# A change to a kernel

A Trainium2 kernel in raw Bass. Each change is traced through the code before it is run; then its result is given, and at the end why.

## The inputs

From the reference program:

~~~python
D_MODEL = 1024
BATCH = 1
SEQ = 2048
DEPTH = 1
N_MIXERS = 3
NORM_EPS = 1e-6
RW_HEAD = 64
RW_HEADS = D_MODEL // RW_HEAD
RW_WIDTH = RW_HEADS * RW_HEAD
RW_DECAY_RANK = 64
RW_AAA_RANK = 64
RW_VRES_RANK = 32
RW_GN_EPS = 64e-5
SSD_EXPAND = 2
SSD_WIDTH = SSD_EXPAND * D_MODEL
SSD_HEAD = 64
SSD_HEADS = SSD_WIDTH // SSD_HEAD
SSD_GROUPS = 8
SSD_STATE = 128
SSD_CONV = 4
SSD_CHUNK = 128
SSD_CONV_DIM = SSD_WIDTH + 2 * SSD_GROUPS * SSD_STATE
SB_HEAD = 64
SB_HEADS = D_MODEL // SB_HEAD
SB_WIDTH = SB_HEADS * SB_HEAD
SB_BLOCK = 128
SB_SCALE = 1.0 / math.sqrt(SB_HEAD)
MIX_WIDTH = D_MODEL
CONV_WIDTH = MIX_WIDTH // 2
ATTN_HEADS = 8
HEAD_DIM = (MIX_WIDTH - CONV_WIDTH) // ATTN_HEADS
ATTN_WIDTH = ATTN_HEADS * HEAD_DIM
CONV_K = 3
DILATED_CONFIGS = ((128, 1), (512, 4), (2048, 16))
Q_BLOCK = 128
NUM_BUCKETS = 32
MAX_DISTANCE = 1024
EPS = 1e-6
NEG = -1e30
_drawn_inputs = setup_inputs
def setup_inputs(seed=0):
    out = dict(first_inputs(seed))
    for name, value in second_inputs(seed + 1).items():
        if name != "x":
            out[name + "_2"] = value
    return out
def setup_inputs(seed=0):
    import zlib
    import numpy as np
    out = dict(_drawn_inputs(seed))
    spreads = {}
    factors = {'l0_w_up': 4.522,
     'l0_gn_b': 8.0,
     'conv_b_2': 8.0,
     'q_norm_w_2': 8.0,
     'k_norm_w_2': 8.0,
     'rel_bias_2': 3.568}
    for name, (base, spread) in spreads.items():
        noise = np.random.default_rng([zlib.crc32(name.encode()), seed]).standard_normal(out[name].shape)
        drawn = base * np.exp(spread * noise) if base else spread * noise
        out[name] = __import__('jax').numpy.asarray(drawn.astype(out[name].dtype))
    for name, factor in factors.items():
        out[name] = (out[name] * factor).astype(out[name].dtype)
    return out
~~~

## The kernel

This version passes the check below. Parts that the changes do not touch are left out, as marked.

~~~python
import math
from contextlib import ExitStack
import numpy as np
import concourse.bass as bass
from concourse import mybir
F32 = mybir.dt.float32
F16 = mybir.dt.float16
ALU = mybir.AluOpType
ACT = mybir.ActivationFunctionType
AX = mybir.AxisListType
ds = bass.ds
T = 2048
D = 1024
KT = D // 128
HALF = T // 2
HB = HALF // 512
RANK = 64
EPS = 1e-6
VEC_NAMES = ["norm1", "mu_r", "mu_k", "mu_v", "mu_g", "mu_w", "mu_a", "w0", "a0", "k_k", "k_a", "r_k",
             "gn_w", "gn_b", "norm2"]
V = {n: KT * i for i, n in enumerate(VEC_NAMES)}
NVEC = KT * len(VEC_NAMES)
# ... lines 23 to 29 left out
HEADS = 8
DH = 64
OROW = HEADS * (DH + 2)
VROW = HEADS * (DH + 1)
class Semaphores:
    def __init__(self, nc, scope):
        self.nc, self.made = nc, []
        scope.callback(self.clear)
    def new(self, name):
        self.made.append(self.nc.alloc_semaphore(name))
        return self.made[-1]
    def clear(self):
        self.nc.clear_and_free_semaphores(self.made)
        self.nc.all_engine_barrier()
def firm_wait(eng, sem, value, passed):
    eng.wait_ge(sem, value)
    eng.sem_inc(passed, 1)
class Place:
    def __init__(self, eng, sems, per, t, ahead=1, lag=0):
        self.eng, self.sems, self.per, self.t, self.ahead, self.sent = eng, sems, per, t, ahead, {}
# ... lines 50 to 66 left out
    def did(self, ins, name, by=1):
# ... lines 68 to 74 left out
def product_parts(w_hi, w_lo, x_hi, x_lo):
    return ((w_hi, x_hi), (w_hi, x_lo), (w_lo, x_hi))
def norm_phase(nc, name, src, h, gain, rel_bias, onehot, lines, skew, s_skew):
    NB = T // 512
    with ExitStack() as c:
        sems = Semaphores(nc, c)
        sq = [c.enter_context(nc.sbuf_tensor(f"{name}_sq{i}", [128, 512], F32)) for i in range(4)]
        ones = c.enter_context(nc.sbuf_tensor(f"{name}_ones", [128, 128], F32))
        s_ones = sems.new(f"{name}_ones")
        var = c.enter_context(nc.sbuf_tensor(f"{name}_var", [128, T], F32))
        rstd = c.enter_context(nc.sbuf_tensor(f"{name}_rstd", [128, T], F32))
        total = [c.enter_context(nc.psum_tensor(f"{name}_total{i}", [128, 512], F32)) for i in range(NB)]
        loaded = [sems.new(f"{name}_loaded{k}") for k in range(KT)]
        squared = sems.new(f"{name}_squared")
        summed = sems.new(f"{name}_summed")
        meaned = sems.new(f"{name}_meaned")
        rooted = sems.new(f"{name}_rooted")
        inverted = sems.new(f"{name}_inverted")
        rb = c.enter_context(nc.sbuf_tensor(f"{name}_rb", [BUCKETS + 1, HEADS], F32))
        hot = c.enter_context(nc.sbuf_tensor(f"{name}_hot", [BUCKETS + 1, len(DILATIONS), SKEW], F32))
        flat = c.enter_context(nc.sbuf_tensor(f"{name}_flat", [HEADS, len(DILATIONS), SKEW], F32))
        line_ps = [c.enter_context(nc.psum_tensor(f"{name}_line{g}", [128, 512], F32)) for g in range(len(DILATIONS))]
        s_neg, s_bias, s_line, s_flat, s_lines = (sems.new(f"{name}_{n}") for n in ("neg", "bias", "line", "flat",
                                                                                    "lines"))
        block = c.enter_context(nc.Block())
        @block.gpsimd
        def _(pool):
            pool.memset(ones[:], 1.0).then_inc(s_ones, 1)
            pool.memset(rb[:], NEG).then_inc(s_neg, 1)
            pool.wait_ge(s_neg, 1)
            pool.dma_start(rb[0:BUCKETS, :], rel_bias).then_inc(s_bias, 16)
            pool.dma_start(hot[:], onehot).then_inc(s_bias, 16)
            pool.wait_ge(s_flat, len(DILATIONS))
            pool.dma_start(lines.rearrange("(g n) x -> n g x", n=HEADS), flat[:]).then_inc(s_lines, 16)
            pool.wait_ge(s_lines, 16)
            for g in range(len(DILATIONS)):
                heads = slice(g * HEADS, (g + 1) * HEADS)
                pool.dma_start(skew[heads].rearrange("n (p x) -> n p x", x=SKEW),
                               lines[heads].unsqueeze(1).to_broadcast([HEADS, 128, SKEW])).then_inc(s_skew, 16)
        @block.sync
        def _(sp):
            for k in range(KT):
                if src is not None:
                    sp.dma_start(h[:, k, :], src[:, k, :]).then_inc(loaded[k], 16)
        @block.scalar
        def _(act):
            for b in range(NB):
                for k in range(KT):
                    n = b * KT + k
                    if src is not None:
                        act.wait_ge(loaded[k], 16)
                    if n >= 4:
                        act.wait_ge(summed, n - 3)
                    act.activation(sq[n % 4][:], h[:, k, 512 * b:512 * b + 512], ACT.Square).then_inc(squared, 1)
            for b in range(NB):
                act.wait_ge(meaned, b + 1)
                act.activation(rstd[:, 512 * b:512 * b + 512], var[:, 512 * b:512 * b + 512],
                               ACT.Sqrt).then_inc(rooted, 1)
        @block.tensor
        def _(pe):
            pe.wait_ge(s_ones, 1)
            pe.wait_ge(s_bias, 32)
            for g in range(len(DILATIONS)):
                pe.matmul(line_ps[g][0:HEADS, 0:SKEW], rb[:], hot[:, g, :], start=True, stop=True).then_inc(s_line, 1)
            for b in range(NB):
                for k in range(KT):
                    pe.wait_ge(squared, b * KT + k + 1)
                    pe.matmul(total[b][:], ones[:], sq[(b * KT + k) % 4][:],
                              start=k == 0, stop=k == KT - 1).then_inc(summed, 1)
        @block.vector
        def _(dve):
            for g in range(len(DILATIONS)):
                dve.wait_ge(s_line, g + 1)
                dve.tensor_copy(flat[:, g, :], line_ps[g][0:HEADS, 0:SKEW]).then_inc(s_flat, 1)
            for b in range(NB):
                dve.wait_ge(summed, KT * (b + 1))
                dve.tensor_scalar(var[:, 512 * b:512 * b + 512], total[b][:], 1.0 / D, EPS,
                                  ALU.mult, ALU.add).then_inc(meaned, 1)
            for b in range(NB):
                col = slice(512 * b, 512 * b + 512)
                dve.wait_ge(rooted, b + 1)
                dve.reciprocal(var[:, col], rstd[:, col]).then_inc(inverted, 1)
                dve.wait_ge(inverted, b + 1)
# ... lines 158 to 233 stand in the diff
        def sb(n, shape, dt=F32):
            return c.enter_context(nc.sbuf_tensor(f"pj_{n}", shape, dt))
        def sem(n):
            return sems.new(f"pj_{n}")
        QT = T // 4
        x_lo = [sb(f"x_lo{i}", [128, KT, QT], F32R) for i in range(2)]
        x_hi = [sb(f"x_hi{i}", [128, KT, QT], F32R) for i in range(2)]
        x = [sb(f"x{i}", [128, QT]) for i in range(2)]
        w = sb("w", [128, KT, 128])
        w_lo = sb("w_lo", [128, KT, KT, 128], F32R)
        w_hi = sb("w_hi", [128, KT, KT, 128], F32R)
        out_sb = [sb(f"out{i}", [128, QT]) for i in range(2)]
        scaled = sb("scaled", [128, QT])
        ps = [c.enter_context(nc.psum_tensor(f"pj_ps{i}", [128, QT], F32)) for i in range(2)]
        s_diff, s_x, s_x_hi, s_x_lo, s_w_hi, s_w_lo = (sem(n) for n in ("diff", "x", "x_hi", "x_lo", "w_hi", "w_lo"))
        s_w = sem("w")
        s_mm, s_ps_free, s_sig = sem("mm"), sem("ps_free"), sem("sig")
        s_out, s_scaled = [sem(f"out{i}") for i in range(2)], sem("scaled")
        block = c.enter_context(nc.Block())
        w_cols = w_in.rearrange("(k p) n -> p k n", p=128)
# ... lines 254 to 261 left out
        def next_input(q, r, last):
# ... lines 263 to 265 left out
            return k, quarter, q * PER + (KT + r), (q + (r // KT + 1) // 4) * KT + (V["mu_r"] + k)
# ... lines 267 to 271 left out
        def _(pool):
            def difference(k, quarter, n):
                t0 = quarter * QT
                pool.wait_ge(s_x_lo, n)
                pool.tensor_tensor(x[k % 2][:], h[:, k, t0:t0 + QT], h[:, k, t0 + 1:t0 + QT + 1],
                                   ALU.subtract).then_inc(s_diff, 1)
            def body(q, r, last):
                if at := next_input(q, r, last):
                    difference(at[0], at[1], at[2] + 1)
            pool.sem_inc(s_x_lo, 2)
            for k in range(KT):
                difference(k, 0, k + 1)
            blocks(pool, body)
        @block.vector
        def _(dve):
            def mix(k, quarter, n, column):
                i, t0 = quarter % 2, quarter * QT
                dve.wait_ge(s_diff, n + 1)
                dve.scalar_tensor_tensor(x[k % 2][:], x[k % 2][:], vec[:, ds(column, 1)],
                                         h[:, k, t0 + 1:t0 + QT + 1], ALU.mult, ALU.add).then_inc(s_x, 1)
                dve.wait_ge(s_x_hi, n + 1)
                dve.tensor_tensor(x_lo[i][:, k, :], x[k % 2][:], x_hi[i][:, k, :],
                                  ALU.subtract).then_inc(s_x_lo, 1)
            def weights(q, j):
                dve.wait_ge(s_w_hi, q * KT + (j + 1))
                dve.tensor_tensor(w_lo[:, j], w[:], w_hi[:, j], ALU.subtract).then_inc(s_w_lo, 1)
            def body(q, r, last):
# ... lines 299 to 302 left out
                if last:
                    i = r % 2
                    dve.wait_ge(s_sig, r + 1)
                    dve.tensor_tensor(out_sb[i][:], ps[i][:], out_sb[i][:], ALU.mult).then_inc(s_ps_free, 1)
# ... lines 307 to 313 left out
        def _(sp):
            sp.sem_inc(s_mm, 1)
            sp.sem_inc(s_w_lo, 1)
            with sp.Fori(0, 4) as q:
                for j in range(KT):
                    sp.wait_ge(s_w_lo, q * KT + (j + 1))
                    sp.dma_start(w[:], w_cols[:, :, ds(q * D + j * 128, 128)]).then_inc(s_w, 16)
        @block.tensor
        def _(pe):
            def body(q, r, last):
# ... lines 324 to 326 left out
                if r < KT:
                    pe.wait_ge(s_w_lo, q * KT + (j + 2))
                pe.wait_ge(s_ps_free, q * PER + (r + 1))
                for k in range(KT):
                    parts = product_parts(w_hi[:, j, k, :], w_lo[:, j, k, :], x_hi[e][:, k, :], x_lo[e][:, k, :])
                    for m, (wp, xp) in enumerate(parts):
                        mm = pe.matmul(ps[i][:], wp, xp, start=k == 0 and m == 0,
                                       stop=k == KT - 1 and m == len(parts) - 1)
                mm.then_inc(s_mm, 1)
            blocks(pe, body)
        @block.scalar
        def _(act):
            def high(k, quarter, n, _):
                act.wait_ge(s_x, n + 1)
                act.copy(x_hi[quarter % 2][:, k, :], x[k % 2][:]).then_inc(s_x_hi, 1)
            def weights(q, j):
                act.wait_ge(s_w, q * (16 * KT) + (16 * j + 16))
                act.copy(w_hi[:, j], w[:]).then_inc(s_w_hi, 1)
            def body(q, r, last):
# ... lines 346 to 350 left out
                act.wait_ge(s_mm, n + 2)
                act.wait_ge(s_out[i], q * (8 * PER) + (16 * (r // 2) + 16))
                if last:
                    act.activation(out_sb[i][:], ps[i][:], ACT.Sigmoid).then_inc(s_sig, 1)
                elif q == 1:
                    act.wait_ge(s_scaled, 16 * r)
                    act.copy(out_sb[i][:], ps[i][:])
                    act.activation(scaled[:], ps[i][:], ACT.Copy,
                                   scale=vec[:, V["k_k"] + r % KT:V["k_k"] + r % KT + 1]).then_inc(s_ps_free, 1)
# ... lines 360 to 378 left out
def rwkv_low_rank(nc, h, vec, w_in, w_up, a_up, proj):
    with ExitStack() as c:
        sems = Semaphores(nc, c)
        def sb(n, shape, dt=F32):
            return c.enter_context(nc.sbuf_tensor(f"lr_{n}", shape, dt))
        def sem(n):
            return sems.new(f"lr_{n}")
# ... lines 386 to 391 left out
        ps = [c.enter_context(nc.psum_tensor(f"lr_ps{i}", [128, HALF], F32)) for i in range(2)]
        s_diff, s_xs, s_mm, s_ps_free, s_small = (sem(n) for n in ("diff", "xs", "mm", "ps_free", "small"))
        s_out = [sem(f"out{i}") for i in range(2)]
        block = c.enter_context(nc.Block())
        w_cols = w_in.rearrange("(k p) n -> p k n", p=128)
        proj_rows = proj.rearrange("q (j p) t -> q p j t", p=128)
        @block.gpsimd
        def _(pool):
            for r in range(2):
                for hv in range(2):
                    for k in range(KT):
                        n = (2 * r + hv) * KT + k
                        if n >= 2:
                            pool.wait_ge(s_xs, n - 1)
                        pool.tensor_tensor(diff[n % 2][:], h[:, k, hv * HALF:hv * HALF + HALF],
                                           h[:, k, hv * HALF + 1:hv * HALF + HALF + 1],
                                           ALU.subtract).then_inc(s_diff, 1)
        @block.vector
        def _(dve):
            for r in range(2):
                for hv in range(2):
                    if r > 0:
                        dve.wait_ge(s_mm, hv + 1)
                    for k in range(KT):
                        n = (2 * r + hv) * KT + k
                        m = V["mu_w"] + r * KT + k
                        dve.wait_ge(s_diff, n + 1)
                        dve.scalar_tensor_tensor(xs[hv][:, k, :], diff[n % 2][:], vec[:, m:m + 1],
                                                 h[:, k, hv * HALF + 1:hv * HALF + HALF + 1],
                                                 ALU.mult, ALU.add).then_inc(s_xs, 1)
        @block.sync
        def _(sp):
            sp.dma_start(lo_w[:], w_cols[:, :, 4 * D:4 * D + 2 * RANK]).then_inc(s_small, 16)
            sp.dma_start(up[0][:], w_up).then_inc(s_small, 16)
            sp.dma_start(up[1][:], a_up).then_inc(s_small, 16)
# ... lines 427 to 526 left out
        self.eng, self.sems, self.per, self.t = eng, sems, per, t
# ... lines 528 to 534 left out
    def did(self, ins, name, by=1):
        ins.then_inc(self.sems[name], by)
def rwkv_recurrence(nc, proj, yT, vec, consts, gn_row):
    with ExitStack() as c:
        sems = Semaphores(nc, c)
        def sb(n, shape, dt=F32):
            return c.enter_context(nc.sbuf_tensor(f"rw_{n}", shape, dt))
# ... lines 542 to 552 left out
        sq, am, bt, kt, rk, bv = (sb(n, tile) for n in ("sq", "am", "bt", "kt", "rk", "bv"))
# ... lines 554 to 599 left out
        block = c.enter_context(nc.Block())
        p_view = proj.rearrange("q (j p) t -> q p j t", p=128)
        y_view = yT.rearrange("(j p) t -> p j t", p=128)
        TILES = T // 128
# ... lines 604 to 1177 left out
def output_projection(nc, name, src, y, w_out, residual, dst):
    per = dict(w0=16, w1=16, w_hi=2, w_lo=2, res0=32, res1=32, out0=32, out1=32, mm=4, sum=4)
    with ExitStack() as c:
        sems = Semaphores(nc, c)
        def sb(n, shape, dt=F32):
            return c.enter_context(nc.sbuf_tensor(f"{name}_{n}", shape, dt))
        S = {n: sems.new(f"{name}_{n}") for n in per}
        s_y = [sems.new(f"{name}_y{k}") for k in range(4)]
        s_y_hi, s_y_lo = sems.new(f"{name}_y_hi"), sems.new(f"{name}_y_lo")
        y_hi, y_lo = (sb(n, [128, KT, T], F32R) for n in ("y_hi", "y_lo"))
        w = [sb(f"w{i}", [128, KT, 128]) for i in range(2)]
        w_hi = [sb(f"w_hi{i}", [128, KT, 128], F32R) for i in range(2)]
        w_lo = [sb(f"w_lo{i}", [128, KT, 128], F32R) for i in range(2)]
        res = [sb(f"res{i}", [128, HALF]) for i in range(2)]
        out = [sb(f"out{i}", [128, HALF]) for i in range(2)]
        ps = [c.enter_context(nc.psum_tensor(f"{name}_ps{i}", [128, HALF], F32)) for i in range(2)]
        block = c.enter_context(nc.Block())
        w_cols = w_out.rearrange("(k p) n -> p k n", p=128)
        res_v = residual.rearrange("(j p) t -> j p t", p=128)
        dst_v = dst.rearrange("(j p) t -> j p t", p=128)
# ... lines 1198 to 1204 left out
        def part(dram, c2, i, hv):
# ... lines 1206 to 1219 left out
        def _(sp):
# ... lines 1221 to 1237 left out
            for n in range(LOADED):
                if n >= 4:
                    sp.wait_ge(s_y_lo, n - 3)
                sp.dma_start(stage[n % 4][:], src[128 * (n // 2):128 * (n // 2) + 128,
                                                  HALF * (n % 2):HALF * (n % 2) + HALF]).then_inc(s_y[n % 4], 16)
            sp.wait_ge(s_y_lo, LOADED)
# ... lines 1244 to 1247 left out
        def _(act):
# ... lines 1249 to 1251 left out
            def store(at, c2, i):
                for hv in range(2):
                    at.need("sum", 2 * i + hv + 1)
                    at.did(act.dma_start(part(dst_v, c2, i, hv), out[hv][:]), f"out{hv}", 16)
            for n in range(2 * KT):
                if n < LOADED:
                    act.wait_ge(s_y[n % 4], 16 * (n // 4 + 1))
                act.copy(at_half(y_hi, n), value(n)).then_inc(s_y_hi, 1)
# ... lines 1260 to 1263 left out
        def _(pe):
            with pe.Fori(0, PAIRS) as c2:
                at = Place(pe, S, per, c2)
                for i in range(2):
                    at.need("w_lo", i + 1)
                    for hv in range(2):
                        if i:
                            at.need("sum", hv + 1)
                        else:
                            at.prev("sum", 3 + hv)
                        for k in range(KT):
                            if i == 0 and hv == 0:
                                pe.wait_ge(s_y_lo, 2 * k + 2)
                            parts = product_parts(w_hi[i], w_lo[i], y_hi, y_lo)
                            for m, (wp, yp) in enumerate(parts):
                                for b in range(HB):
                                    t0 = HALF * hv + 512 * b
                                    last = pe.matmul(ps[hv][:, 512 * b:512 * b + 512], wp[:, k, :],
                                                     yp[:, k, t0:t0 + 512], start=k == 0 and m == 0,
                                                     stop=k == KT - 1 and m == len(parts) - 1)
                        at.did(last, "mm")
                at.end()
        @block.vector
        def _(dve):
            def split(at, i):
                at.need("w_hi", i + 1)
                at.did(dve.tensor_tensor(w_lo[i][:], w[i][:], w_hi[i][:], ALU.subtract), "w_lo")
            def add(at, c2, i):
                for hv in range(2):
                    at.need("mm", 2 * i + hv + 1)
                    at.need(f"res{hv}", 16 * (i + 1))
                    if i:
                        at.need(f"out{hv}", 16)
                    else:
                        at.prev(f"out{hv}", 32)
                    at.did(dve.tensor_tensor(out[hv][:], ps[hv][:], res[hv][:], ALU.add), "sum")
            for n in range(2 * KT):
# ... lines 1301 to 1306 stand in the diff
    order = (2, 0, 1, 3)
    per = dict(w0=32, w1=32, w_hi=4, w_lo=4, mm=8, gc=2, zu=2, tap0=1, tap1=1, tap2=1, gb=2, sig=2, sil=2, yc=1,
               out=16)
    with ExitStack() as c:
        sems = Semaphores(nc, c)
        def sb(n, shape, dt=F32):
            return c.enter_context(nc.sbuf_tensor(f"cv_{n}", shape, dt))
        S = {n: sems.new(f"cv_{n}") for n in (*per, "passed")}
        s_zero = sems.new("cv_zero")
        w = [sb(f"w{i}", [128, KT, 128]) for i in range(2)]
        w_hi = [sb(f"w_hi{i}", [128, KT, 128], F32R) for i in range(2)]
        w_lo = [sb(f"w_lo{i}", [128, KT, 128], F32R) for i in range(2)]
        gc, conv = sb("gc", [128, T]), sb("conv", [128, T])
        sig = gc
        zu = sb("zu", [128, T + 2])
        vec = sb("vec", [128, 4, CB])
        ps = [c.enter_context(nc.psum_tensor(f"cv_ps{i}", [128, HALF], F32)) for i in range(4)]
        block = c.enter_context(nc.Block())
        w_cols = w_in.rearrange("(k p) n -> p k n", p=128)
        def half(hv, shift=0):
            return slice(HALF * hv + shift, HALF * hv + HALF + shift)
# ... lines 1328 to 1336 left out
        def _(sp):
            for n in per:
                sp.sem_inc(S[n], per[n])
            with sp.Fori(0, CB) as g:
                at = Place(sp, S, per, g)
                for m in range(4):
                    at.settle()
                    if m < 2:
                        at.prev("mm", 2 * m + 6)
# ... lines 1346 to 1350 left out
        def _(pe):
            with pe.Fori(0, CB) as g:
                at = Place(pe, S, per, g)
                for m in range(4):
                    at.need("w_lo", m + 1)
                    for hv in range(2):
# ... lines 1357 to 1360 left out
                        for k in range(KT):
                            parts = product_parts(w_hi[m % 2], w_lo[m % 2], h2_hi, h2_lo)
# ... lines 1363 to 1371 left out
        def _(act):
# ... lines 1373 to 1392 left out
            act.dma_start(vec[:], cvec).then_inc(s_zero, 16)
# ... lines 1394 to 1396 left out
        def _(pool):
            pool.memset(zu[:, 0:1], 0.0).then_inc(s_zero, 1)
            pool.memset(zu[:, T + 1:T + 2], 0.0).then_inc(s_zero, 1)
# ... lines 1400 to 1403 left out
                at.did(dve.tensor_tensor(w_lo[m % 2][:], w[m % 2][:], w_hi[m % 2][:], ALU.subtract), "w_lo")
# ... lines 1405 to 1436 left out
def attention_projections(nc, h2_hi, h2_lo, w_in, qk, v_rows, gains, headsum, z_gate):
# ... lines 1438 to 1440 left out
    with ExitStack() as c:
        sems = Semaphores(nc, c)
        def sb(n, shape, dt=F32):
            return c.enter_context(nc.sbuf_tensor(f"at_{n}", shape, dt))
# ... lines 1445 to 1447 left out
        w_hi, w_lo = (sb(n, [128, 2, KT, 128], F32R) for n in ("w_hi", "w_lo"))
        sq, root = ([sb(f"{n}{i}", [128, HALF]) for i in range(2)] for n in ("sq", "root"))
        out = [[sb(f"out{i}{hv}", [128, 4, 4, DH + 1]) for hv in range(2)] for i in range(2)]
        gain = sb("gain", [128, 2])
        ps = [c.enter_context(nc.psum_tensor(f"at_ps{i}", [128, HALF], F32)) for i in range(2)]
        ms = [c.enter_context(nc.psum_tensor(f"at_ms{i}", [128, HALF], F32)) for i in range(2)]
        block = c.enter_context(nc.Block())
        w_cols = w_in.rearrange("(k p) n -> p k n", p=128)
# ... lines 1456 to 1539 left out
        def _(pool):
            for i in range(2):
                for hv in range(2):
                    pool.wait_ge(S[f"out{i}{hv}"], 16 * (3 * PAIRS + 1))
                    pool.memset(out[i][hv][:, :, :, DH:DH + 1], 1.0).then_inc(s_one, 1)
# ... lines 1545 to 1588 left out
                at.did(dve.tensor_tensor(w_lo[:, i], w[i][:], w_hi[:, i], ALU.subtract), "w_lo")
# ... lines 1590 to 1605 left out
                            at.did(dve.tensor_scalar(root[hv][:], ms[hv][:], 1.0 / DH, EPS, ALU.mult, ALU.add), "var")
# ... lines 1607 to 1659 left out
def window_attention(nc, qk_dram, v_rows, skew, s_skew, ident, partial):
    NG = len(DILATIONS)
    STEPS, TILES = window_steps()
    NS = len(STEPS)
    NV, NO = 8, 6
    with ExitStack() as c:
        sems = Semaphores(nc, c)
        def sb(n, shape, dt=F32):
            return c.enter_context(nc.sbuf_tensor(f"wa_{n}", shape, dt))
        def sem(n):
            return sems.new(f"wa_{n}")
# ... lines 1671 to 1685 left out
        s_out = [sem(f"out{i}") for i in range(NO)]
        s_stage, s_scores, s_reduced, s_exps, s_turned, s_weights, s_values, s_copied = (
            sem(n) for n in ("stage", "scores", "reduced", "exps", "turned", "weights", "values", "copied"))
        block = c.enter_context(nc.Block())
# ... lines 1690 to 1698 left out
        def store(sp, t):
            g, w, col, q0, k0, parts = STEPS[t]
            dil = DILATIONS[g]
            sp.wait_ge(s_copied, 2 * t + 2)
            sp.dma_start(partial[g, q0:q0 + dil * (QB - 1) + 1:dil, :],
                         ob[t % NO][:].rearrange("p h e -> p (h e)")).then_inc(s_out[t % NO], 16)
# ... lines 1705 to 1828 left out
            def weights(t, n):
                g, w, col, q0, k0, parts = STEPS[t]
                pair = 4 * t + n
                dve.wait_ge(s_turned, pair + 1)
                if pair >= 2:
                    dve.wait_ge(s_values, pair - 1)
                if all(rows == 128 for _, rows, _ in parts):
                    last = dve.tensor_copy(pt[pair % 2][:, :, 0:len(parts), :], P_PS[pair % 2][:, :, 0:len(parts), :])
                else:
                    for k, (_, rows, _) in enumerate(parts):
                        last = dve.tensor_copy(pt[pair % 2][0:rows, :, k, :], P_PS[pair % 2][0:rows, :, k, :])
                last.then_inc(s_weights, 1)
# ... lines 1841 to 1854 left out
        def _(act):
            def exps(t, n):
                g, w, col, q0, k0, parts = STEPS[t]
# ... lines 1858 to 1862 left out
                for m in range(2):
                    h = 2 * n + m
                    last = act.activation(p[u % 2][:, jj, m, 0:w], sc[u % 2][:, jj, m, 0:w], ACT.Exp,
                                          bias=ob[t % NO][:, h, DH + 1:DH + 2], scale=-1.0)
                last.then_inc(s_exps, 1)
            def copy(t, hf):
                act.wait_ge(s_values, 4 * t + 2 * hf + 2)
                act.copy(ob[t % NO][:, 4 * hf:4 * hf + 4, 0:DH + 1],
                         O_PS[hf][:, 0:4 * (DH + 1)].rearrange("p (h e) -> p h e", e=DH + 1)).then_inc(s_copied, 1)
# ... lines 1872 to 1881 left out
def merge_attention(nc, partial, z_gate, y2, ident):
    NG = len(DILATIONS)
    with ExitStack() as c:
        sems = Semaphores(nc, c)
        def sb(n, shape, dt=F32):
            return c.enter_context(nc.sbuf_tensor(f"mg_{n}", shape, dt))
        S = {n: sems.new(f"mg_{n}") for n in (*MG_PER, "passed")}
        in_per = dict(in0=16, in1=16, z0=16, z1=16)
        SI = {n: sems.new(f"mg_{n}") for n in in_per}
        SI["passed"] = S["passed"]
        part = [sb(f"part{i}", [128, NG, HEADS, DH + 2]) for i in range(2)]
        z = [sb(f"z{i}", [128, CB, 128]) for i in range(2)]
        prod = [sb(f"prod{i}", [128, NG, HEADS, DH]) for i in range(2)]
        top, tot, inv = sb("top", [128, HEADS]), sb("tot", [128, HEADS]), sb("inv", [128, HEADS])
        e, ed = sb("e", [128, NG, HEADS]), sb("ed", [128, NG, HEADS])
        ps = [c.enter_context(nc.psum_tensor(f"mg_ps{i}", [128, CB, 128], F32)) for i in range(2)]
        block = c.enter_context(nc.Block())
# ... lines 1899 to 1921 left out
        def _(act):
            for at, pin, par, t0 in tiles(act):
                at.need("low")
                at.prev1("wg")
                at.did(act.activation(e[:], ed[:], ACT.Exp), "e")
# ... lines 1927 to 1935 left out
                at.did(dve.tensor_tensor(ed[:], spread(top[:]), m, ALU.subtract), "low")
# ... lines 1937 to 1954 left out
        def _(pool):
            for at, pin, par, t0 in tiles(pool):
                at.need("prod")
                at.did(pool.tensor_tensor(prod[par][:, 0], prod[par][:, 0], prod[par][:, 1], ALU.add), "o1")
                at.need("o1")
                at.did(pool.tensor_tensor(prod[par][:, 0], prod[par][:, 0], prod[par][:, 2], ALU.add), "o2")
        @block.tensor
        def _(pe):
            for at, pin, par, t0 in tiles(pe):
                at.need("o2")
                at.prev("gated")
                for j in range(CB):
                    last = pe.transpose(ps[par][:, j, :], prod[par][:, 0, 2 * j:2 * j + 2, :]
                                        .rearrange("p h d -> p (h d)"), ident)
                at.did(last, "tr")
def build(nc, xT, vecs, gn_row, consts, w_in, w_up, a_up, w_out, w_in2, cvec, gains, rel_bias, onehot, w_out2, outT,
          dbg=None):
    NG = len(DILATIONS)
    def dram(n, shape):
        if dbg and n in dbg:
            return dbg[n]
        return nc.dram_tensor(n, shape, F32, kind="Internal").ap()
    proj, yT, x2T = dram("proj", (7, D, T)), dram("yT", (D, T)), dram("x2T", (D, T))
    y_conv, z_gate = dram("y_conv", (CW, T)), dram("z_gate", (CW, T))
    qk_dram, v_rows = dram("qk_dram", (2, CW, T)), dram("v_rows", (T, VROW))
    lines = dram("lines", (NG * HEADS, SKEW))
    skew, partial = dram("skew", (NG * HEADS, 128 * SKEW)), dram("partial", (NG, T, OROW))
    with ExitStack() as c:
        sems = Semaphores(nc, c)
        vec = c.enter_context(nc.sbuf_tensor("vec", [128, NVEC], F32))
        basic = c.enter_context(nc.sbuf_tensor("basic", [128, 256], F32))
        s_const, s_skew = sems.new("s_const"), sems.new("s_skew")
        with nc.Block() as block:
            @block.sync
            def _(sp):
                sp.dma_start(vec[:], vecs).then_inc(s_const, 16)
                sp.dma_start(basic[:], consts[:, 0:256]).then_inc(s_const, 16)
                sp.wait_ge(s_const, 32)
        ident, headsum = basic[:, 0:128], basic[:, 128:256]
        with ExitStack() as c1:
            h = c1.enter_context(nc.sbuf_tensor("h", [128, KT, T + 1], F32))
            s_zero = Semaphores(nc, c1).new("s_zero")
            with nc.Block() as block:
                @block.gpsimd
                def _(pool):
                    pool.memset(h[:, :, 0:1], 0.0).then_inc(s_zero, 1)
                    pool.wait_ge(s_zero, 1)
            norm_phase(nc, "n1", xT.rearrange("(k p) t -> p k t", p=128), h[:, :, 1:T + 1],
                       vec[:, V["norm1"]:V["norm1"] + KT], rel_bias, onehot, lines, skew, s_skew)
# ... lines 2004 to 2015 stand in the diff
        with ExitStack() as c4:
            y2 = c4.enter_context(nc.sbuf_tensor("y2", [128, CB, T], F32))
            merge_attention(nc, partial, z_gate, y2, ident)
            output_projection(nc, "o2", y_conv, y2, w_out2, x2T, outT)
def kernel(**inputs):
    import concourse.bacc as bacc
    from concourse.bass_utils import run_bass_kernel_spmd
    a = {k: np.asarray(v) for k, v in inputs.items()}
    order = [a["l0_norm"], *(a["l0_mu"][i] for i in (0, 2, 3, 5, 1, 4)), a["l0_w0"], a["l0_a0"], a["l0_k_k"],
             a["l0_k_a"], a["l0_r_k"].reshape(-1), a["l0_gn_w"], a["l0_gn_b"], a["norm_w_2"]]
    conv = np.concatenate([a["conv_w_2"], a["conv_b_2"][None]])
    arrays = dict(
        xT=a["x"][0].T,
        vecs=np.stack(order).reshape(-1, KT, 128).transpose(2, 0, 1).reshape(128, -1),
        gn_row=a["l0_gn_w"][None], consts=shape_constants(),
        w_in=a["l0_w_in"], w_up=a["l0_w_up"], a_up=a["l0_a_up"], w_out=a["l0_w_out"], w_in2=a["w_in_2"],
        cvec=conv.reshape(4, CB, 128).transpose(2, 0, 1),
        gains=np.stack([np.tile(a["q_norm_w_2"], 2), np.tile(a["k_norm_w_2"], 2)], 1),
        rel_bias=a["rel_bias_2"], onehot=bucket_constants(), w_out2=a["w_out_2"],
# ... lines 2035 to 2037 left out
    aps = {k: nc.dram_tensor(k, v.shape, F32, kind="ExternalInput").ap() for k, v in arrays.items()}
    outT = nc.dram_tensor("outT", (D, T), F32, kind="ExternalOutput").ap()
    build(nc, **aps, outT=outT)
    r = run_bass_kernel_spmd(nc, [arrays], core_ids=[0])
    return np.ascontiguousarray(r.results[0]["outT"].T)[None]
~~~

## The check

Each version is built for the chip and then run in the instruction-level simulator with its race detector on. The run must end, and the outputs must be finite and agree with the reference within bounds. A version can fail by a data race, a semaphore race, a deadlock, NaN or inf, wrong values, a read of memory that it has not written, or a refusal by the build. The simulator fills memory that was never written with NaN and refuses most reads of bytes that still belong to an earlier tile.

## Change 1, to the kernel above

~~~diff
--- before.py
+++ after.py
@@ -158,76 +158,6 @@
                 for k in range(KT):
                     dve.scalar_tensor_tensor(h[:, k, col], h[:, k, col], gain[:, k:k + 1], var[:, col],
                                              ALU.mult, ALU.mult)
-def split_norm_phase(nc, name, src, h_hi, h_lo, gain):
-    NB = T // 512
-    with ExitStack() as c:
-        sems = Semaphores(nc, c)
-        h = [c.enter_context(nc.sbuf_tensor(f"{name}_h{i}", [128, KT, 512], F32)) for i in range(2)]
-        sq = [c.enter_context(nc.sbuf_tensor(f"{name}_sq{i}", [128, 512], F32)) for i in range(4)]
-        ones = c.enter_context(nc.sbuf_tensor(f"{name}_ones", [128, 128], F32))
-        s_ones = sems.new(f"{name}_ones")
-        var, rstd = (c.enter_context(nc.sbuf_tensor(f"{name}_{n}", [128, T], F32)) for n in ("var", "rstd"))
-        total = [c.enter_context(nc.psum_tensor(f"{name}_total{i}", [128, 512], F32)) for i in range(NB)]
-        loaded = [sems.new(f"{name}_loaded{b}") for b in range(NB)]
-        squared, summed, meaned, rooted, inverted, scaled, high, low = (
-            sems.new(f"{name}_{n}") for n in ("squared", "summed", "meaned", "rooted", "inverted", "scaled", "high",
-                                              "low"))
-        block = c.enter_context(nc.Block())
-        def cols(b):
-            return slice(512 * b, 512 * b + 512)
-        @block.gpsimd
-        def _(pool):
-            pool.memset(ones[:], 1.0).then_inc(s_ones, 1)
-        @block.sync
-        def _(sp):
-            for b in range(NB):
-                if b >= 2:
-                    sp.wait_ge(low, KT * (b - 1))
-                sp.dma_start(h[b % 2][:], src[:, :, cols(b)]).then_inc(loaded[b], 16)
-        @block.scalar
-        def _(act):
-            def squares(b):
-                act.wait_ge(loaded[b], 16)
-                for k in range(KT):
-                    n = b * KT + k
-                    if n >= 4:
-                        act.wait_ge(summed, n - 3)
-                    act.activation(sq[n % 4][:], h[b % 2][:, k, :], ACT.Square).then_inc(squared, 1)
-            squares(0)
-            for b in range(NB):
-                act.wait_ge(meaned, b + 1)
-                act.activation(rstd[:, cols(b)], var[:, cols(b)], ACT.Sqrt).then_inc(rooted, 1)
-                if b == 0:
-                    squares(1)
-                for k in range(KT):
-                    act.wait_ge(scaled, b * KT + k + 1)
-                    act.copy(h_hi[:, k, cols(b)], h[b % 2][:, k, :]).then_inc(high, 1)
-                if 1 <= b and b + 1 < NB:
-                    squares(b + 1)
-        @block.tensor
-        def _(pe):
-            pe.wait_ge(s_ones, 1)
-            for b in range(NB):
-                for k in range(KT):
-                    pe.wait_ge(squared, b * KT + k + 1)
-                    pe.matmul(total[b][:], ones[:], sq[(b * KT + k) % 4][:],
-                              start=k == 0, stop=k == KT - 1).then_inc(summed, 1)
-        @block.vector
-        def _(dve):
-            for b in range(NB):
-                dve.wait_ge(summed, KT * (b + 1))
-                dve.tensor_scalar(var[:, cols(b)], total[b][:], 1.0 / D, EPS, ALU.mult, ALU.add).then_inc(meaned, 1)
-                dve.wait_ge(rooted, b + 1)
-                dve.reciprocal(var[:, cols(b)], rstd[:, cols(b)]).then_inc(inverted, 1)
-                dve.wait_ge(inverted, b + 1)
-                for k in range(KT):
-                    part = h[b % 2][:, k, :]
-                    dve.scalar_tensor_tensor(part, part, gain[:, k:k + 1], var[:, cols(b)],
-                                             ALU.mult, ALU.mult).then_inc(scaled, 1)
-                for k in range(KT):
-                    dve.wait_ge(high, b * KT + k + 1)
-                    dve.tensor_tensor(h_lo[:, k, cols(b)], h[b % 2][:, k, :], h_hi[:, k, cols(b)],
-                                      ALU.subtract).then_inc(low, 1)
 def rwkv_projections(nc, h, vec, w_in, proj):
     with ExitStack() as c:
         sems = Semaphores(nc, c)
@@ -1301,6 +1231,216 @@
                 dve.wait_ge(s_y_hi, n + 1)
                 dve.tensor_tensor(at_half(y_lo, n), value(n), at_half(y_hi, n), ALU.subtract).then_inc(s_y_lo, 1)
             pairs(dve, split, add)
+def normed_output(nc, src, w_out, residual, dst, gain, h2_hi, h2_lo, early_hi, early_lo):
+    NB, BANKS, RING = T // 512, 6, 3
+    STEPS = NB * KT
+    with ExitStack() as c:
+        sems = Semaphores(nc, c)
+        def sb(n, shape, dt=F32):
+            return c.enter_context(nc.sbuf_tensor(f"no_{n}", shape, dt))
+        def sem(n):
+            return sems.new(f"no_{n}")
+        w = [sb(f"w{i}", [128, KT, 128]) for i in range(2)]
+        w_hi, w_lo = ([sb(f"{n}{i}", [128, KT, 128], F32R) for i in range(RING)] for n in ("w_hi", "w_lo"))
+        y_hi, y_lo = (sb(n, [128, KT, 512], F32R) for n in ("y_hi", "y_lo"))
+        res = [sb(f"res{i}", [128, 512]) for i in range(RING)]
+        acc, ones = sb("acc", [128, 512]), sb("ones", [128, 128])
+        sq = [sb(f"sq{i}", [128, 512]) for i in range(2)]
+        eps = sb("eps", [128, 1])
+        ps = [c.enter_context(nc.psum_tensor(f"no_ps{i}", [128, 512], F32)) for i in range(BANKS)]
+        var = [c.enter_context(nc.psum_tensor(f"no_var{i}", [128, 512], F32)) for i in range(2)]
+        s_w = [sem(f"w{i}") for i in range(2)]
+        s_y, s_out = ([sem(f"{n}{k}") for k in range(KT)] for n in ("y", "out"))
+        s_res = [sem(f"res{i}") for i in range(RING)]
+        (s_ones, s_w_hi, s_w_lo, s_y_hi, s_y_lo, s_y_free, s_mm, s_sum, s_square, s_acc, s_total, s_log, s_inv,
+         s_scaled, s_high) = (sem(n) for n in (
+             "ones", "w_hi", "w_lo", "y_hi", "y_lo", "y_free", "mm", "sum", "square", "acc", "total", "log", "inv",
+             "scaled", "high"))
+        block = c.enter_context(nc.Block())
+        w_cols = w_out.rearrange("(k p) n -> p k n", p=128)
+        src_v, res_v, dst_v = (a.rearrange("(j p) t -> p j t", p=128) for a in (src, residual, dst))
+        def cols(b):
+            return slice(512 * b, 512 * b + 512)
+        def y_in(b, k):
+            return early_hi[:, k, cols(b)]
+        def x2(b, j):
+            return early_lo[:, j, cols(b)]
+        @block.sync
+        def _(sp):
+            def load_w(n):
+                if n >= 2:
+                    sp.wait_ge(s_w_lo, n - 1)
+                j = n % KT
+                sp.dma_start(w[n % 2][:], w_cols[:, :, 128 * j:128 * j + 128]).then_inc(s_w[n % 2], 16)
+            def load_y(b, k):
+                sp.dma_start(y_in(b, k), src_v[:, k, cols(b)]).then_inc(s_y[k], 16)
+            def load_res(n):
+                sp.dma_start(res[n % RING][:], res_v[:, n % KT, cols(n // KT)]).then_inc(s_res[n % RING], 16)
+            def store(n):
+                b, j = n // KT, n % KT
+                sp.wait_ge(s_sum, n + 1)
+                sp.dma_start(dst_v[:, j, cols(b)], x2(b, j)).then_inc(s_out[j], 16)
+                if n + RING < STEPS:
+                    load_res(n + RING)
+            load_w(0)
+            for k in range(KT):
+                load_y(0, k)
+                if k == 3:
+                    load_w(1)
+            for n in range(RING):
+                load_res(n)
+            for n in range(STEPS):
+                if n + 2 < STEPS:
+                    load_w(n + 2)
+                if n % KT == 0 and n + KT < STEPS:
+                    sp.wait_ge(s_y_lo, n + KT)
+                    for k in range(KT):
+                        load_y(n // KT + 1, k)
+                if n:
+                    store(n - 1)
+            store(STEPS - 1)
+            for j in range(KT):
+                sp.wait_ge(s_out[j], 16 * NB)
+        @block.gpsimd
+        def _(pool):
+            pool.memset(ones[:], 1.0).then_inc(s_ones, 1)
+            pool.memset(eps[:], EPS).then_inc(s_ones, 1)
+            for b in range(NB):
+                for j in range(1, KT):
+                    n = b * KT + j
+                    pool.wait_ge(s_square, n + 1)
+                    if j > 1:
+                        pool.wait_ge(s_acc, (KT - 1) * b + j - 1)
+                    pool.tensor_tensor(acc[:], acc[:], sq[n % 2][:], ALU.add).then_inc(s_acc, 1)
+        @block.scalar
+        def _(act):
+            def weights(n):
+                if n >= RING:
+                    act.wait_ge(s_mm, n - RING + 1)
+                act.wait_ge(s_w[n % 2], 16 * (n // 2 + 1))
+                act.copy(w_hi[n % RING][:], w[n % 2][:]).then_inc(s_w_hi, 1)
+            def y_high(b, k):
+                if b:
+                    if k == KT - 1:
+                        act.wait_ge(s_mm, KT * b)
+                    else:
+                        act.wait_ge(s_y_free, (KT - 1) * (b - 1) + k + 1)
+                act.wait_ge(s_y[k], 16 * (b + 1))
+                act.copy(y_hi[:, k, :], y_in(b, k)).then_inc(s_y_hi, 1)
+            def square(n):
+                b, j = n // KT, n % KT
+                act.wait_ge(s_sum, n + 1)
+                if j == 0:
+                    act.wait_ge(s_total, b)
+                    target = acc
+                else:
+                    act.wait_ge(s_acc, (KT - 1) * b + max(j - 2, 0))
+                    target = sq[n % 2]
+                act.activation(target[:], x2(b, j), ACT.Square).then_inc(s_square, 1)
+            def root(b):
+                act.wait_ge(s_total, b + 1)
+                act.activation(var[b % 2][:], var[b % 2][:], ACT.Ln, scale=1.0 / D, bias=eps[:]).then_inc(s_log, 1)
+                act.wait_ge(s_log, b + 1)
+                act.activation(var[b % 2][:], var[b % 2][:], ACT.Exp, scale=-0.5).then_inc(s_inv, 1)
+            def high(b, k):
+                act.wait_ge(s_scaled, KT * b + k + 1)
+                act.copy(h2_hi[:, k, cols(b)], x2(b, k)).then_inc(s_high, 1)
+            act.preload_act_table_set("natural_log_exp_and_others")
+            weights(0)
+            for k in range(KT):
+                y_high(0, k)
+            weights(1)
+            for n in range(STEPS):
+                b, j = n // KT, n % KT
+                if n + 2 < STEPS:
+                    weights(n + 2)
+                if n:
+                    square(n - 1)
+                if b and j == 1:
+                    root(b - 1)
+                if b and 2 <= j < 6:
+                    high(b - 1, 2 * (j - 2))
+                    high(b - 1, 2 * (j - 2) + 1)
+                if j == KT - 1 and b + 1 < NB:
+                    for k in range(KT):
+                        y_high(b + 1, k)
+            square(STEPS - 1)
+            root(NB - 1)
+            for k in range(KT):
+                high(NB - 1, k)
+        @block.tensor
+        def _(pe):
+            def total(b):
+                pe.wait_ge(s_acc, (KT - 1) * (b + 1))
+                if b >= 2:
+                    pe.wait_ge(s_scaled, KT * (b - 1))
+                pe.matmul(var[b % 2][:], ones[:], acc[:], start=True, stop=True).then_inc(s_total, 1)
+            pe.wait_ge(s_ones, 2)
+            for n in range(STEPS):
+                b, j = n // KT, n % KT
+                pe.wait_ge(s_w_lo, n + 1)
+                if n >= BANKS:
+                    pe.wait_ge(s_sum, n - BANKS + 1)
+                for k in range(KT):
+                    if j == 0:
+                        pe.wait_ge(s_y_lo, n + k + 1)
+                    parts = product_parts(w_hi[n % RING][:, k, :], w_lo[n % RING][:, k, :], y_hi[:, k, :], y_lo[:, k, :])
+                    for m, (wp, yp) in enumerate(parts):
+                        last = pe.matmul(ps[n % BANKS][:], wp, yp, start=k == 0 and m == 0,
+                                         stop=k == KT - 1 and m == len(parts) - 1)
+                    if j == KT - 1 and k < KT - 1:
+                        last.then_inc(s_y_free, 1)
+                last.then_inc(s_mm, 1)
+                if b and j == 0:
+                    total(b - 1)
+            total(NB - 1)
+        @block.vector
+        def _(dve):
+            def weights(n):
+                dve.wait_ge(s_w_hi, n + 1)
+                dve.tensor_tensor(w_lo[n % RING][:], w[n % 2][:], w_hi[n % RING][:], ALU.subtract).then_inc(s_w_lo, 1)
+            def y_low(b, k):
+                dve.wait_ge(s_y_hi, KT * b + k + 1)
+                dve.tensor_tensor(y_lo[:, k, :], y_in(b, k), y_hi[:, k, :], ALU.subtract).then_inc(s_y_lo, 1)
+            def add(n):
+                b, j = n // KT, n % KT
+                dve.wait_ge(s_mm, n + 1)
+                dve.wait_ge(s_res[n % RING], 16 * (n // RING + 1))
+                dve.tensor_tensor(x2(b, j), ps[n % BANKS][:], res[n % RING][:], ALU.add).then_inc(s_sum, 1)
+            def scale(b, k):
+                dve.wait_ge(s_inv, b + 1)
+                dve.wait_ge(s_out[k], 16 * (b + 1))
+                dve.scalar_tensor_tensor(x2(b, k), x2(b, k), gain[:, k:k + 1], var[b % 2][:],
+                                         ALU.mult, ALU.mult).then_inc(s_scaled, 1)
+            def low(b, k):
+                dve.wait_ge(s_high, KT * b + k + 1)
+                dve.tensor_tensor(h2_lo[:, k, cols(b)], x2(b, k), h2_hi[:, k, cols(b)], ALU.subtract)
+            weights(0)
+            for k in range(KT):
+                y_low(0, k)
+            weights(1)
+            for n in range(STEPS):
+                b, j = n // KT, n % KT
+                if n + 2 < STEPS:
+                    weights(n + 2)
+                if n:
+                    add(n - 1)
+                if b and 2 <= j < 6:
+                    scale(b - 1, 2 * (j - 2))
+                    scale(b - 1, 2 * (j - 2) + 1)
+                if b and 3 <= j < 7:
+                    low(b - 1, 2 * (j - 3))
+                    low(b - 1, 2 * (j - 3) + 1)
+                if j == KT - 1 and b + 1 < NB:
+                    for k in range(KT):
+                        y_low(b + 1, k)
+            add(STEPS - 1)
+            scale(NB - 1, 0)
+            scale(NB - 1, 1)
+            for k in range(KT):
+                low(NB - 1, k)
+                if k + 2 < KT:
+                    scale(NB - 1, k + 2)
 CW = D // 2
 CB = CW // 128
 def conv_branch(nc, h2_hi, h2_lo, w_in, cvec, y2):
@@ -2004,12 +2144,13 @@
             rwkv_projections(nc, h, vec, w_in, proj)
             rwkv_low_rank(nc, h, vec, w_in, w_up, a_up, proj)
         rwkv_recurrence(nc, proj, yT, vec, consts, gn_row)
-        output_projection(nc, "o1", yT, None, w_out, xT, x2T)
         with ExitStack() as c3:
             with ExitStack() as c4:
+                with nc.sbuf_tensor("early_hi", [128, KT, T], F32) as early_hi:
+                    with nc.sbuf_tensor("early_lo", [128, KT, T], F32) as early_lo:
+                        pass
                 h2_hi, h2_lo = (c4.enter_context(nc.sbuf_tensor(n, [128, KT, T], F32R)) for n in ("h2_hi", "h2_lo"))
-                split_norm_phase(nc, "n2", x2T.rearrange("(k p) t -> p k t", p=128), h2_hi, h2_lo,
-                                 vec[:, V["norm2"]:V["norm2"] + KT])
+                normed_output(nc, yT, w_out, xT, x2T, vec[:, V["norm2"]:V["norm2"] + KT], h2_hi, h2_lo, early_hi, early_lo)
                 conv_branch(nc, h2_hi, h2_lo, w_in2, cvec, y_conv)
                 attention_projections(nc, h2_hi, h2_lo, w_in2, qk_dram, v_rows, gains, headsum, z_gate)
             window_attention(nc, qk_dram, v_rows, skew, s_skew, ident, partial)
~~~

### Trace

1. Hunks.
 - Hunk 1 removes `split_norm_phase`; its only printed call goes too.
 - Hunk 2 adds `normed_output`: output projection, residual add, norm and hi/lo split in 32 steps (NB=4 blocks × KT=8). It has rings `w` 2, `w_hi/w_lo` 3, `res` 3, `sq` 2, `ps` 6 banks, `var` 2 banks, and new semaphores.
 - Hunk 3 drops the "o1" call, allocates and releases `early_hi/early_lo`, allocates `h2_hi/h2_lo`, and calls the new function.

2. Space. PSUM holds 6+2 = 8 banks, which is all of them. SBUF bytes per partition: vec 480, basic 1024, h2 131072, w 8192, w_hi/w_lo 24576, y_hi/y_lo 32768, res 6144, acc 2048, ones 512, sq 4096, eps 4 (32 if padded). The sum is about 210944, against about 208 KiB. About 2 KiB remains, so it fits.

3. Aliasing. Does `early_hi` share bytes with `h2_hi`? Both early tensors are opened nested and released in reverse, then two tensors of the same size are opened in the same order. A stack allocator gives the same addresses, 4 bytes per element in both dtypes. Block b's `high` overwrites `y_in(b, k)` after `s_scaled`. That follows `s_inv`, `s_total`, the adds and the matmuls, which waited on `s_y_lo` for block b, so `y_in(b)` is dead by then. Loads for block b+1 touch other columns. `low` reads and writes the same elements in place. Its other readers are finished: square before total, the store through `s_out`, high through `s_high`. The overlap is safe if the `s_out` wait means what it says; step 9 tests that.

4. Weight ring. `load_w(n)` waits `s_w_lo >= n-1`, so step n-2 was split and slot n%2 is free. The ACT copy waits `s_mm >= n-2`, so matmul n-3 is complete before `w_hi[n%3]` is rewritten. DVE follows `s_w_hi`. For n=3: `s_mm >= 1`; for n=31: `s_mm >= 29`. On `s_w[n%2]` the next load is issued only after the previous one was consumed, so its count is unambiguous.

5. y ring. Loads for block 1 are issued at SP n=0 after `s_y_lo >= 8`; for block 3 at n=16 after 24. Each `s_y[k]` therefore has one load in flight. `y_high(1,0)` waits `s_y_free >= 1`, raised by matmul 7's last part for k=0; `y_high(1,7)` waits `s_mm >= 8`. For b=3, k=6 the value is 7*2+7=21, the total after three last columns. PE had waited on `s_y_lo`, so DVE's read of the old `y_hi` is covered as well.

6. Squares and acc. `square(8b)` writes `acc` after `s_total >= b`. Pool's add j waits `s_square >= n+1` and, for j>1, `s_acc >= 7b+j-1`. The slot `sq[n%2]` is reused after `s_acc >= 7b+max(j-2,0)`: for b=1, j=1 the value 7 covers sq of step 7; for j=3 the value 8 covers j=1. `total(b)` waits `7(b+1)`. Pool touches SBUF only. These close.

7. PSUM and roots. Matmul n waits `s_sum >= n-5`, so bank n%6 was evacuated. `var[b%2]` is reused by `total(2)` after `s_scaled >= 8`, which is block 0's scales, and by `total(3)` after 16. ACT runs Ln then Exp in place with `s_log` between them; `eps` is ordered through PE's `s_ones >= 2` and `s_total`. `add` and `scale` have one PSUM tensor input each, which is legal. Ln and Exp share one set, as the Trainium skill's ScalarE page says; exp(-0.5·ln(mean+eps)) is the inverse root.

8. Deadlock. Take the turn at n=8. ACT `weights(10)` needs `s_mm >= 8`. Matmul 7 needs w_lo 8 (split at DVE step 5) and `s_sum >= 2`. ACT `y_high(1,·)` at step 7 follows `square(6)`, which needs `add(6)` at DVE step 7, before `y_low(1,·)`. `total(0)` after matmul 8 needs `square(7)` at ACT step 8. `root(0)` at ACT step 9 follows `square(8)`, and `scale(0,0)` at DVE step 10 follows `add(9)`. In the tail, scale 0 and 1 precede low 0, and scale k+2 precedes low k+2. No cycle appears.

9. Stores. `store(n)` ends in `.then_inc(s_out[j], 16)` with one semaphore per column j, used by all four blocks. DVE's `dve.wait_ge(s_out[k], 16 * (b + 1))` must mean that block b's store of column k has read x2 before the scale overwrites it. Could block b+1's store of the same column be in flight by then? SP waits only `s_sum >= n+1` before a store and checks `s_out` only at the end. `scale(0,0)` and `scale(0,1)` stand in DVE step n=10, after `add(8)` in step 9 and `add(9)` in step 10. So `s_sum` is 9, then 10, and SP may issue store(8) into `s_out[0]` and store(9) into `s_out[1]` before DVE reaches `s_out[0] >= 16`.

10. Does anything else force store(0) complete before store(8)? After store(0), SP waits on `s_w_lo`, `s_y_lo` and `s_sum`. `load_res(3)` uses another semaphore and says nothing about store(0). No engine waits on `s_out[0]` before `scale(0,0)`. So two DMAs share the semaphore, unordered with the wait. The Trainium skill's DMA page says that two DMAs in flight on one semaphore can let later engine completions fill the earlier count, and asks for one semaphore per in-flight slot. Here 16 can be met by a mixture of store(0) and store(8).

11. Other columns. `scale(0,2)` stands in step 11 after `add(10)`, so store(10) into `s_out[2]` may be issued too; column 3's next store needs `add(11)` in step 12, after the wait. Columns 4 to 7 are likewise clear. Blocks 1 and 2 repeat the fault at steps 18–19 and 26–27. The last block waits for 64 with no later store, so it is clean.

12. Contrast with `s_res`: `load_res(n+3)` follows `s_sum >= n+1`, and `add(n)` had waited on the load, so that ring is ordered. Only `s_out` lacks such a link.

13. Weighing. Values would probably be right in practice, since store(0) has about eight steps to finish, and deadlock and space are closed. The forecast fault is the `s_out[0]` wait at DVE step 10, which increments of store(0) and store(8) can both meet. Its data consequence, scale overwriting x2 under an unfinished store, comes from the same gap and ranks second. A pass remains possible if the detector treats stores on one queue as ordered.

Verdict before the run: it fails with a semaphore race (chance of passing: 32 in 100).

### Result

The version passed the check. It also gave the right result on a Trainium2 chip.

## Why change 1 passed

A near version failed with a semaphore race:

~~~text
SemaphoreRace: SP (I-27665) increments semaphore 104:no_y0 from 16 to 32 and is not ordered after Activation (I-27938)'s wait for it >= 16, which can be met by SP (I-27651) (incremented it to 16) and also by this update: on hardware the wait may pass after either.
~~~

From that version to this one:

~~~diff
--- before.py
+++ after.py
@@ -1294,4 +1294,5 @@
                     load_w(n + 2)
                 if n % KT == 0 and n + KT < STEPS:
+                    sp.wait_ge(s_y_lo, n + KT)
                     for k in range(KT):
                         load_y(n // KT + 1, k)
~~~

The place closest to breaking is `s_out[j]`, shared by four stores per column. `scale(0,0)` waits for 16 while `store(8)` may already be issued, since it needs only `s_sum >= 9`. The rule that decides: a shared count is safe if the earlier DMA has fully counted before the later one is issued.

`store(0)` queues `load_res(3)` right behind its own DMA on SP. `add(3)` waits `s_res[0] >= 32`, and `add(8)`, later on DVE, gates `store(8)`. By the DMA page a semaphore increment is a strongly ordered write, landing after every earlier write of its SDMA engine. Both transfers have 128 partitions outermost, so k = 16, and all 16 engines have counted for `store(0)`. The same chain joins `store(n)` to `store(n + 8)`. That the checker reasons this way is likely; no message shows it.

The near version lacks `sp.wait_ge(s_y_lo, n + KT)`. Its `load_y(1, 0)` waits at most for `s_w_lo >= 1`, which proves only `load_w(0)`, queued before `load_y(0, 0)`. So the update from 16 to 32 on `no_y0` could meet Activation's wait for 16. With the line, `s_y_lo >= 8` puts all block 0 waits first.

The trace in hindsight. Step 10 went wrong: "`load_res(3)` uses another semaphore and says nothing about store(0)". It assumed that proof of a store must come through the store's own semaphore. The increment of a later DMA on the same issuing engine, over the same 16 engines, is also proof, by the strongly ordered write on the DMA page. The page's warning that completion is not FIFO rests on a later DMA that uses fewer engines; here both use 16.

Following `load_res(n + RING)` inside `store(n)` to `dve.wait_ge(s_res[n % RING], ...)` in `add` would have shown that `store(0)` is finished before `store(8)` is issued. Step 9's suspicion of two stores in flight on `s_out[0]`, step 11's repeats of it, step 12's "Only `s_out` lacks such a link" and step 13's second-ranked overwrite of x2 fall with it. The passing version has neither fault. Step 5 read the deciding `s_y_lo` wait correctly, and the space sum in step 2 recounts to 210944 with `eps` padded.

To carry over. When successive DMAs share one semaphore, check whether the earlier is proved complete before the later is issued, including through an awaited DMA queued between them on the same issuing engine. That proof needs the awaited DMA to use every SDMA engine that the earlier one used.
